# A change to a kernel

A Trainium2 kernel in raw Bass. Each change is traced through the code before it is run; then its result is given, and at the end why.

## The inputs

From the reference program:

~~~python
D_MODEL = 1024
BATCH = 1
SEQ = 512
DEPTH = 1
CHUNK = 64
QUERY_BLOCK = 2 * CHUNK
SB_HEADS = 8
SB_HEAD_DIM = 64
SB_WIDTH = SB_HEADS * SB_HEAD_DIM
CONV_GROUPS = 8
CONV_WIDTH = D_MODEL // 2
CONV_K = 3
N_BRANCHES = 2
IN_WIDTH = 3 * SB_WIDTH + 3 * CONV_WIDTH + N_BRANCHES * D_MODEL
PEER_HEADS = 8
PEER_QUERY_DIM = 256
PEER_HALF = PEER_QUERY_DIM // 2
N_KEYS = 128
N_EXPERTS = N_KEYS * N_KEYS
PEER_TOPK = 16
PEER_TOKEN_BLOCK = 128
RMS_EPS = 1e-6
kernel_name = 'hybrid_stickbreak_shortconv_peer'
_drawn_inputs = setup_inputs
def setup_inputs(seed: int = 0) -> dict:
    key = jax.random.key(seed)
    ks = jax.random.split(key, 16)
    f32 = jnp.float32
    nrm = lambda k, shape, s: jax.random.normal(k, shape, f32) * s
    return {
        'x': nrm(ks[0], (BATCH, SEQ, D_MODEL), 1.0),
        'norm_mix': 1.0 + nrm(ks[1], (DEPTH, D_MODEL), 0.02),
        'w_in': nrm(ks[2], (DEPTH, D_MODEL, IN_WIDTH), D_MODEL ** -0.5),
        'conv_w': nrm(ks[3], (DEPTH, CONV_K, 1, CONV_WIDTH), CONV_K ** -0.5),
        'conv_b': nrm(ks[4], (DEPTH, CONV_WIDTH), 0.01),
        'w_branch_a': nrm(ks[5], (DEPTH, SB_WIDTH, D_MODEL), SB_WIDTH ** -0.5),
        'w_branch_b': nrm(ks[6], (DEPTH, CONV_WIDTH, D_MODEL), CONV_WIDTH ** -0.5),
        'w_out': nrm(ks[7], (DEPTH, D_MODEL, D_MODEL), D_MODEL ** -0.5),
        'norm_ffn': 1.0 + nrm(ks[8], (DEPTH, D_MODEL), 0.02),
        'w_q': nrm(ks[9], (DEPTH, D_MODEL, PEER_HEADS * PEER_QUERY_DIM), D_MODEL ** -0.5),
        'sub_keys': nrm(ks[10], (DEPTH, PEER_HEADS, 2, N_KEYS, PEER_HALF), PEER_HALF ** -0.5),
        'expert_u': nrm(ks[11], (DEPTH, N_EXPERTS, D_MODEL), D_MODEL ** -0.5),
        'expert_v': nrm(ks[12], (DEPTH, N_EXPERTS, D_MODEL), PEER_HEADS ** -0.5),
        'final_norm': 1.0 + nrm(ks[13], (D_MODEL,), 0.02),
    }
def setup_inputs(seed=0):
    import zlib
    import numpy as np
    out = dict(_drawn_inputs(seed))
    spreads = {}
    factors = {'conv_b': 4.98, 'final_norm': 7.535, 'norm_ffn': 2.675}
    for name, (base, spread) in spreads.items():
        noise = np.random.default_rng([zlib.crc32(name.encode()), seed]).standard_normal(out[name].shape)
        drawn = base * np.exp(spread * noise) if base else spread * noise
        out[name] = __import__('jax').numpy.asarray(drawn.astype(out[name].dtype))
    for name, factor in factors.items():
        out[name] = (out[name] * factor).astype(out[name].dtype)
    return out
~~~

## The kernel

This version passes the check below. Parts that the changes do not touch are left out, as marked.

~~~python
from contextlib import ExitStack
import numpy as np
import concourse.bass as bass
from concourse import mybir
F = mybir.dt.float32
R = mybir.dt.float32r
U32 = mybir.dt.uint32
ALU = mybir.AluOpType
ACT = mybir.ActivationFunctionType
X = mybir.AxisListType.X
ds = bass.ds
P = 128
T = 512
D = 1024
NB = T // P
C = D // P
SBW = 512
CW = 512
HEADS = 8
PAIRS = HEADS // 2
HD = 64
CT = CW // P
KEYS = 128
LISTS = 16
TOPK = 16
EPS = 1e-6
NEG = -3.0e38
FAR = -1.0e30
KB = 1024
PRIMED = 1
AHEAD = 4
# ... lines 32 to 35 left out
ROW = {0: 0, 1: 512, 3: 896, 2: 1024}
ZW = 1280
DB = NB - 1
DT = DB * P
SPARSE = NB - 1
SLOTS = HEADS * TOPK
STEPS = KEYS
RING, RING_D = 5, 7
class Map:
    def __init__(self, nc, base):
        self.nc, self.base = nc, base
    def put(self, name, kb, shape, dt=F):
        return self.nc.alloc_sbuf_tensor_at(name, shape, dt, offset=self.base + int(kb * KB))
def mix_program(nc, sem, psum, m, a, acc, sT, const, u_raw, u_in, u_view, ut_full, score, rank, gain, st):
    ident, iota, tri, ones, causal, gap, vecs = (const[k] for k in (
# ... lines 51 to 65 left out
    spl = m.put("spl", 104, [P, 2, ZW], R)
    qT = m.put("qT", 172, [P, T])
    kT = m.put("kT", 174, [P, T])
    vT = m.put("vT", 176, [P, T])
    v = m.put("v", 178, [P, NB, P])
    cb = m.put("cb", 180, [P, T])
    cc = m.put("cc", 182, [P, T])
    cz = m.put("cz", 184, [P, 2 + T])
    cy = m.put("cy", 187, [P, T])
    ga = m.put("ga", 189, [P, T])
    gb = m.put("gb", 191, [P, T])
    ot = [m.put(f"ot{i}", 193 + 2 * i, [P, T]) for i in range(2)]
    keyT = m.put("keyT", 152, [P, LISTS, KEYS])
    key = m.put("key", 160, [P, LISTS, P])
    rows = m.put("rows", 197, [32, P])
    zeros = m.put("zeros", 199, [P, P])
    count = m.put("count", 199.5, [P, P], U32)
    squared = m.put("squared", 162, [P, NB, D])
    scrap = m.put("scrap", 52, [P, NB, D])
    tri_r = m.put("tri_r", 200, [P, P], R)
    ones_r = m.put("ones_r", 200.5, [P, P], R)
    ss = st[:, 0:2, :]
    var, rs, tmp = (st[:, i, :] for i in range(2, 5))
    pj = psum[0:3]
    zt = psum[3:6]
    av = psum[6]
    tp = psum[7]
    S = {n: sem(n) for n in (
        "rows_in key_in sq_done var_ready root_ready xn_ready vec_T vec_in xT_full xT_hi xT_lo "
        "vT_full v_ready z_full z_copied abs_done soft_done sp_ready sp_hi sp_lo t_full "
        "t_used arg_ready att_ready av_full av_hi av_lo cv_y cv_hi cv_lo "
        "mg_sum mg_hi mg_lo oT_full x_added sum_consts xn_more scales "
        "key_T key_ready s_full s_out gain_in consts vchain vmax conv wcol made raw_b").split()}
    raw_in = [sem(f"raw_in{i}") for i in range(3)]
    w_hi = [sem(f"w_hi{i}") for i in range(3)]
    w_lo = [sem(f"w_lo{i}") for i in range(3)]
    tile_done = [sem(f"tile_done{i}") for i in range(3)]
    taken = [sem(f"taken{i}") for i in range(3)]
    x_in = [sem(f"x_in{b}") for b in range(NB)]
    nb_ring = [psum[3], psum[5], psum[6], psum[7]]
    w_in = a["w_in"][0].rearrange("(c p) f -> p c f", p=P)
    w_q = a["w_q"][0].rearrange("(c p) f -> p c f", p=P)
    w_o = a["w_out"][0].rearrange("(c p) f -> p c f", p=P)
    w_a = a["w_branch_a"][0].rearrange("(c p) f -> p c f", p=P)
    w_b = a["w_branch_b"][0].rearrange("(c p) f -> p c f", p=P)
    L4 = 16
    def mix_sync(sp_):
        for free in (*w_lo, *(S[n] for n in ("t_used", "av_lo", "x_added", "s_out", "oT_full", "s_full"))):
            sp_.sem_inc(free, PRIMED)
        for b in range(NB):
            sp_.dma_start(acc[:, b, :], a["x"][0, b * P:(b + 1) * P, :]).then_inc(x_in[b], 16)
        def load(slot, r, src):
            sp_.wait_ge(S["consts"], 1)
            sp_.wait_ge(w_lo[slot], r + PRIMED)
            n = src.shape[1]
            sp_.dma_start(raw[slot][:, 0:n, :], src).then_inc(raw_in[slot], 16)
# ... lines 122 to 150 left out
        for out_, in_, op, fill, step, per in (
                (ident, zeros, ALU.not_equal, 1.0, -1, 1),
                (tri, ones, ALU.is_ge, 0.0, -1, 1),
                (causal, ones, ALU.is_gt, 0.0, 1, -1),
                (gap, zeros, ALU.is_gt, FAR, 1, -1)):
# ... lines 156 to 161 left out
        def split(slot, r):
            pool.wait_ge(w_hi[slot], r + 1)
            nc.gpsimd.tensor_tensor(wl[slot][:], raw[slot][:], wh[slot][:].bitcast(F),
                                    ALU.subtract).then_inc(w_lo[slot], 1)
# ... lines 166 to 174 left out
    def mix_tensor(pe):
        def chunk(out, slot, hi, lo, i, at, first, last):
            for n, (w, x) in enumerate(((wh, hi), (wh, lo), (wl, hi))):
                done = nc.tensor.matmul(out, w[slot][:, at, :], x[:, i, :],
                                        start=(first and n == 0), stop=(last and n == 2))
            return done
        def three_pass(out, slot, hi, lo, chunks, w0=0):
            for i in range(chunks):
                last = chunk(out, slot, hi, lo, i, w0 + i, i == 0, i == chunks - 1)
            return last
        def project(slot, r, hi, lo):
            pe.wait_ge(w_lo[slot], r + 1 + PRIMED)
            pe.wait_ge(taken[slot], r)
            three_pass(pj[slot][:], slot, hi, lo, C).then_inc(tile_done[slot], 1)
        def norm_transposes(c, blocks):
            for b in blocks:
                last = nc.tensor.transpose(nb_ring[c % len(nb_ring)][:, b * P:(b + 1) * P],
                                           xn[:, b, c * P:(c + 1) * P], ident[:])
            if b == NB - 1:
                last.then_inc(S["xT_full"], 1)
        def norm_project(first, r, parts):
            ring = len(nb_ring)
            for ready, more, blocks in parts[:-1]:
                pe.wait_ge(S["xn_ready"], ready)
                if more:
                    pe.wait_ge(S["xn_more"], more)
                for c in range(ring):
                    norm_transposes(c, blocks)
            pe.wait_ge(w_hi[0], r + 1)
            pe.wait_ge(taken[0], r)
            for c in range(C):
                for n, x in enumerate((xh, xl)):
                    pe.wait_ge(S[("xT_hi", "xT_lo")[n]], first + c + 1)
                    nc.tensor.matmul(pj[0][:], wh[0][:, c, :], x[:, c, :], start=(c == 0 and n == 0), stop=False)
                if c == 0:
                    ready, more, blocks = parts[-1]
                    pe.wait_ge(S["xn_ready"], ready)
                    pe.wait_ge(S["xn_more"], more)
                if c + ring < C:
                    norm_transposes(c + ring, blocks)
            pe.wait_ge(w_lo[0], r + 1 + PRIMED)
            for c in range(C):
                last = nc.tensor.matmul(pj[0][:], wl[0][:, c, :], xh[:, c, :], start=False, stop=(c == C - 1))
            last.then_inc(tile_done[0], 1)
        def scores(p, e):
            pe.wait_ge(taken[1], p * 2 + 1)
            if e == 0:
                pe.wait_ge(S["t_used"], p * 2 + PRIMED)
            else:
                pe.wait_ge(S["z_copied"], p * 2 + 1)
            h = slice(e * HD, (e + 1) * HD)
            for kb, o in ROW.items():
                last = nc.tensor.matmul(zt[o // T][:, o % T:o % T + T - kb * P], kT[h, kb * P:(kb + 1) * P],
                                        qT[h, kb * P:], start=True, stop=True)
            last.then_inc(S["z_full"], 1)
        def sums(p, e):
            pe.wait_ge(S["sp_lo"], p * 2 + e + 1)
            pe.wait_ge(S["z_copied"], p * 2 + 2)
            pe.wait_ge(S["t_used"], p * 2 + e + PRIMED)
            for kb, o in ROW.items():
                for jb in range(kb, NB):
                    for half in (sph, spl):
                        last = nc.tensor.matmul(
                            zt[o // T][:, o % T + (jb - kb) * P:o % T + T - kb * P], (tri_r if jb == kb else ones_r)[:],
                            half[:, e, ROW[jb]:ROW[jb] + T - jb * P], start=(jb == kb and half is sph),
                            stop=(jb == NB - 1 and half is spl))
            last.then_inc(S["t_full"], 1)
        def outputs(p):
            pe.wait_ge(S["av_lo"], p + PRIMED)
            pe.wait_ge(S["v_ready"], p + 1)
            for e in range(2):
                h = slice(e * HD, (e + 1) * HD)
                pe.wait_ge(S["att_ready"], p * 2 + e + 1)
                for kb in range(NB):
                    last = nc.tensor.matmul(av[h, kb * P:], v[:, kb, h], z[:, e, ROW[kb]:ROW[kb] + T - kb * P],
                                            start=(kb == 0), stop=(kb == NB - 1))
            last.then_inc(S["av_full"], 1)
        def transpose_v(p):
            pe.wait_ge(taken[2], p * 2 + 1)
            for b in range(NB):
                last = nc.tensor.transpose(tp[:, b * P:(b + 1) * P], vT[:, b * P:(b + 1) * P], ident[:])
            last.then_inc(S["vT_full"], 1)
        pe.wait_ge(S["consts"], 1)
        pe.wait_ge(S["rows_in"], 64)
        nc.tensor.transpose(pj[0][:, 0:32], rows[:, :], ident[0:32, 0:32]).then_inc(S["vec_T"], 1)
        pe.wait_ge(S["vec_in"], 1)
        norm_project(0, 0, ((2, 0, (0, 1)), (3, 1, (2, 3)), (5, 1, range(NB))))
        def pair(p, r, before=None):
            if before is not None:
                project(0, r, xh, xl)
                sums(before, 0)
            project(1, r, xh, xl)
            if before is not None:
                sums(before, 1)
            project(2, r, xh, xl)
            if before is not None:
                outputs(before)
            scores(p, 0)
            project(0, r + 1, xh, xl)
            transpose_v(p)
            scores(p, 1)
            project(1, r + 1, xh, xl)
            project(2, r + 1, xh, xl)
        pair(0, 0)
        pe.wait_ge(S["sum_consts"], 1)
        with pe.Fori(1, PAIRS) as p:
            pair(p, p * 2, before=p - 1)
        def gated(r, before=None):
            project(0, r, xh, xl)
            if before is not None:
                sums(before, 0)
            project(1, r, xh, xl)
            if before is not None:
                sums(before, 1)
                outputs(before)
            pe.wait_ge(S["av_lo"], PAIRS + PRIMED)
            pe.wait_ge(S["cv_lo"], CT)
            pe.wait_ge(w_lo[2], r + 1 + PRIMED)
            pe.wait_ge(taken[2], r)
            three_pass(pj[2][:], 2, ath, atl, 4)
            three_pass(zt[0][:], 2, cvh, cvl, 4, w0=4).then_inc(tile_done[2], 1)
        gated(PAIRS * 2, before=PAIRS - 1)
        with pe.Fori(PAIRS * 2 + 1, L4) as r:
            gated(r)
        def transpose_keys(g):
            for q in range(4):
                last = nc.tensor.transpose(zt[1 + g % 2][:, q * P:(q + 1) * P], key[:, 4 * g + q, :], ident[:])
            last.then_inc(S["key_T"], 1)
        def transpose_out(slot, i):
            pe.wait_ge(taken[slot], i + (L4 + 1))
            pe.wait_ge(S["x_added"], i * 2 + slot + PRIMED)
            for b in range(NB):
                last = nc.tensor.transpose(tp[:, b * P:(b + 1) * P], ot[slot][:, b * P:(b + 1) * P], ident[:])
            last.then_inc(S["oT_full"], 1)
        pe.wait_ge(w_lo[0], L4 + 1 + PRIMED)
        pe.wait_ge(taken[0], L4)
        pe.wait_ge(S["mg_lo"], C - 1)
        for c in range(C):
            if c == C - 1:
# ... lines 314 to 316 left out
                pe.wait_ge(S["mg_lo"], C)
            last = chunk(pj[0][:], 0, mgh, mgl, c, c, c == 0, c == C - 1)
        last.then_inc(tile_done[0], 1)
        with pe.Fori(0, C // 2 - 1) as i:
# ... lines 321 to 331 left out
        def score_list(slot, i):
            pe.wait_ge(taken[slot], i + (L4 + C // 2 + 1))
            pe.wait_ge(S["s_out"], i * 2 + PRIMED)
            at = slice(i * 2 + slot, i * 2 + slot + 1) if isinstance(i, int) else ds(i * 2 + slot, 1)
            for b in range(NB):
                last = nc.tensor.matmul(zt[slot][:, b * P:(b + 1) * P], ot[slot][:, b * P:(b + 1) * P],
                                        keyT[:, at, :], start=True, stop=True)
            last.then_inc(S["s_full"], 1)
        L5 = L4 + C // 2
        norm_project(C, L5, ((7, 3, range(NB)), (11, 3, range(NB))))
        with pe.Fori(0, LISTS // 2 - 1) as i:
            project(1, i + L5, xh, xl)
            score_list(0, i)
            project(0, i + (L5 + 1), xh, xl)
            score_list(1, i)
        pe.wait_ge(u_in[0], 16)
        for c in range(C):
            last = nc.tensor.transpose(psum[6 + c // 4][:, c % 4 * P:c % 4 * P + P], u_raw[0][:, c * P:(c + 1) * P], ident[:])
        last.then_inc(ut_full[0], 1)
        project(1, L5 + LISTS // 2 - 1, xh, xl)
        score_list(0, LISTS // 2 - 1)
        score_list(1, LISTS // 2 - 1)
    def mix_scalar(act):
        def norm_hi(first, gain):
            for c in range(C):
                act.wait_ge(S["xT_full"], first + c + 1)
                nc.scalar.activation(xh[:, c, :], nb_ring[c % 4][:], ACT.Copy,
                                     scale=vecs[:, gain + c:gain + c + 1]).then_inc(S["xT_hi"], 1)
        def copy_scores(p, e):
            act.wait_ge(S["z_full"], p * 2 + e + 1)
            for b, n in enumerate((T, T, ZW - 2 * T)):
                last = nc.scalar.activation(z[:, e, b * T:b * T + n], zt[b][:, 0:n], ACT.Copy)
            last.then_inc(S["z_copied"], 1)
        def softplus(p, e):
            act.wait_ge(S["abs_done"], p * 2 + e + 1)
            nc.scalar.activation(sp[:, e, :], sp[:, e, :], ACT.Exp, scale=-1.0).then_inc(S["soft_done"], 1)
            act.wait_ge(S["soft_done"], p * 4 + 2 * e + 1)
            nc.scalar.activation(sp[:, e, :], sp[:, e, :], ACT.Ln, bias=1.0).then_inc(S["soft_done"], 1)
        def softplus_hi(p, e):
            act.wait_ge(S["sp_ready"], p * 2 + e + 1)
            nc.scalar.activation(sph[:, e, :], sp[:, e, :], ACT.Copy).then_inc(S["sp_hi"], 1)
        def exps(p, e):
            act.wait_ge(S["arg_ready"], p * 2 + e + 1)
            nc.scalar.activation(z[:, e, :], z[:, e, :], ACT.Exp).then_inc(S["att_ready"], 1)
        def attention_hi(p):
            act.wait_ge(S["av_full"], p + 1)
            nc.scalar.activation(ath[:, ds(p, 1), :] if not isinstance(p, int) else ath[:, p:p + 1, :],
                                 av[:], ACT.Copy).then_inc(S["av_hi"], 1)
        def take(slot, r, out, func=ACT.Copy, scale=1.0):
            act.wait_ge(tile_done[slot], r + 1)
            nc.scalar.activation(out, pj[slot][:], func, scale=scale).then_inc(taken[slot], 1)
        def high(slot, r):
            act.wait_ge(raw_in[slot], r * 16 + 16)
            act.wait_ge(tile_done[slot], r)
            nc.scalar.activation(wh[slot][:], raw[slot][:], ACT.Copy).then_inc(w_hi[slot], 1)
        def both_highs(c):
            act.wait_ge(S["raw_b"], c * 16 + 16)
            high(2, c + (PAIRS + CT))
# ... lines 390 to 402 left out
        act.wait_ge(S["scales"], 2)
        nc.scalar.activation(xn[:, NB - 1, 0:T], acc[:, NB - 1, 0:T], ACT.Copy, scale=rs[:, NB - 1:NB]).then_inc(S["xn_more"], 1)
        high(0, 0)
        norm_hi(0, 0)
        high(1, 0)
        nc.scalar.preload_act_table_set("natural_log_exp_and_others")
        def conv_hi(t):
            at = slice(t, t + 1) if isinstance(t, int) else ds(t, 1)
            act.wait_ge(S["cv_y"], t + 1)
            nc.scalar.activation(cvh[:, at, :], cy[:].unsqueeze(1), ACT.Copy).then_inc(S["cv_hi"], 1)
        def pair(p, r, before=None):
            high(2, r)
            take(0, r, qT[:], scale=HD ** -0.5)
            high(0, r + 1)
            take(1, r, kT[:])
            high(1, r + 1)
            if before is not None:
                exps(before, 0)
                exps(before, 1)
            take(2, r, vT[:])
            high(2, r + 1)
            if before is not None:
                attention_hi(before)
            copy_scores(p, 0)
            take(0, r + 1, cb[:])
            high(0, r + 2)
            softplus(p, 0)
            copy_scores(p, 1)
            softplus_hi(p, 0)
            softplus(p, 1)
            softplus_hi(p, 1)
            take(1, r + 1, cc[:])
            high(1, r + 2)
            conv_hi(p)
        pair(0, 0)
        with act.Fori(1, PAIRS) as p:
            pair(p, p * 2, before=p - 1)
        R0 = PAIRS * 2
        def gated(r, c, before=None):
            both_highs(c)
            if before is not None:
                high(0, r + 1)
                exps(before, 0)
                high(1, r + 1)
                exps(before, 1)
                attention_hi(before)
                nc.scalar.preload_act_table_set("sigmoid_and_others")
                take(0, r, ga[:], ACT.Sigmoid)
                take(1, r, gb[:], ACT.Sigmoid)
            else:
                take(0, r, ga[:], ACT.Sigmoid)
                high(0, r + 1)
                take(1, r, gb[:], ACT.Sigmoid)
                high(1, r + 1)
            at = slice(c, c + 1) if isinstance(c, int) else ds(c, 1)
            act.wait_ge(S["mg_sum"], c + 1)
            nc.scalar.activation(mgh[:, at, :], ga[:].unsqueeze(1), ACT.Copy).then_inc(S["mg_hi"], 1)
            act.wait_ge(S["mg_lo"], c + 1)
        gated(R0, 0, before=PAIRS - 1)
        with act.Fori(R0 + 1, L4) as r:
            gated(r, r - R0)
        def take_keys(g):
            act.wait_ge(S["key_T"], g + 1)
            nc.scalar.activation(keyT[:, 4 * g:4 * g + 4, :], zt[1 + g % 2][:], ACT.Copy).then_inc(S["key_ready"], 1)
        take_keys(0)
        take_keys(1)
# ... lines 469 to 487 left out
        for b in range(NB // 2, NB):
            nc.scalar.activation(xn[:, b, 0:T], acc[:, b, 0:T], ACT.Copy, scale=rs[:, b:b + 1]).then_inc(S["xn_more"], 1)
        norm_hi(C, C)
        high(1, L4 + C // 2)
        def take_query(i, slot):
            act.wait_ge(S["s_full"], i * 2 + PRIMED)
            take(slot, i + (L4 + C // 2), ot[slot][:])
        def copy_list(i, slot):
            act.wait_ge(S["s_full"], i * 2 + (slot + 1 + PRIMED))
            at = slice(i * 2 + slot, i * 2 + slot + 1) if isinstance(i, int) else ds(i * 2 + slot, 1)
            nc.scalar.activation(score[:, :, at, :], zt[slot][:].rearrange("p (b o k) -> p b o k", b=NB, o=1),
                                 ACT.Copy).then_inc(S["s_out"], 1)
        take_query(0, 0)
        high(0, L4 + C // 2 + 1)
# ... lines 502 to 515 left out
        def last_list():
            take_query(L6 + 1, 1)
            copy_list(L6 + 1, 0)
            copy_list(L6 + 1, 1)
        return last_list
    def mix_vector(dve):
        done = [0]
        def chain(ins):
            done[0] += 1
            ins.then_inc(S["vchain"], 1)
            dve.wait_ge(S["vchain"], done[0])
        def scales(nth, blocks):
            va, r, t = (x[:, blocks] for x in (var, rs, tmp))
            nc.vector.tensor_scalar(va, ss[:, 0, blocks], 1.0 / D, EPS, ALU.mult, ALU.add).then_inc(S["var_ready"], 1)
            dve.wait_ge(S["root_ready"], nth)
            chain(nc.vector.reciprocal(r, r))
            chain(nc.vector.tensor_tensor(t, r, r, ALU.mult))
            chain(nc.vector.tensor_tensor(t, t, va, ALU.mult))
            chain(nc.vector.tensor_scalar(t, t, -0.5, 1.5, ALU.mult, ALU.add))
            nc.vector.tensor_tensor(r, r, t, ALU.mult).then_inc(S["scales"], 1)
            dve.wait_ge(S["scales"], nth)
        def scaled(b, columns):
            nc.vector.tensor_scalar(xn[:, b, columns], acc[:, b, columns], rs[:, b:b + 1], None,
                                    ALU.mult).then_inc(S["xn_ready"], 1)
        def squares(half, blocks, columns):
            for b in blocks:
                nc.vector.scalar_tensor_tensor(scrap[:, b, columns], acc[:, b, columns], 1.0, acc[:, b, columns], ALU.mult,
                                               ALU.mult, accum_out=ss[:, half, b:b + 1]).then_inc(S["sq_done"], 1)
        def norm_lo(first, gain):
            for c in range(C):
                dve.wait_ge(S["xT_hi"], first + c + 1)
                nc.vector.scalar_tensor_tensor(xl[:, c, :], nb_ring[c % 4][:], vecs[:, gain + c:gain + c + 1],
                                               xh[:, c, :].bitcast(F), ALU.mult,
                                               ALU.subtract).then_inc(S["xT_lo"], 1)
        chain(nc.vector.memset(cz[:, 0:2], 0.0))
        dve.wait_ge(S["vec_T"], 1)
        nc.vector.tensor_copy(vecs[:], pj[0][:, 0:32]).then_inc(S["vec_in"], 1)
        dve.wait_ge(S["vec_in"], 1)
        for g in range(2):
            dve.wait_ge(S["sq_done"], 2 * g + 2)
            scales(g + 1, slice(2 * g, 2 * g + 2))
            if g == 0:
                scaled(0, slice(0, D))
                scaled(1, slice(0, D))
            else:
                scaled(2, slice(0, T))
                scaled(2, slice(T, D))
                scaled(3, slice(T, D))
        norm_lo(0, 0)
        def take_v(p):
            dve.wait_ge(S["vT_full"], p + 1)
            nc.vector.tensor_copy(v[:], tp[:].rearrange("p (b f) -> p b f", b=NB)).then_inc(S["v_ready"], 1)
        def diagonals(x, e):
            return (x[:, e, 0:2 * T].rearrange("p (b q) -> p b q", b=2)[:, :, 0:P],
                    x[:, e, ROW[3]:ROW[3] + 2 * P].rearrange("p (b q) -> p b q", b=2))
        def wide(mask):
            return mask[:].unsqueeze(1).broadcast_to([P, 2, P])
        def magnitudes(p, e):
            dve.wait_ge(S["z_copied"], p * 2 + e + 1)
            nc.vector.scalar_tensor_tensor(sp[:, e, :], z[:, e, :], -1.0, z[:, e, :], ALU.mult,
                                           ALU.max).then_inc(S["abs_done"], 1)
        def soft(p, e):
            dve.wait_ge(S["soft_done"], p * 4 + 2 * e + 2)
            nc.vector.scalar_tensor_tensor(sp[:, e, :], z[:, e, :], 0.0, sp[:, e, :], ALU.max,
                                           ALU.add).then_inc(S["vmax"], 1)
            dve.wait_ge(S["vmax"], p * 2 + e + 1)
            for part in diagonals(sp, e):
                last = nc.vector.tensor_tensor(part, part, wide(causal), ALU.mult)
            last.then_inc(S["sp_ready"], 1)
        def soft_lo(p, e):
            dve.wait_ge(S["sp_hi"], p * 2 + e + 1)
            nc.vector.tensor_tensor(spl[:, e, :], sp[:, e, :], sph[:, e, :].bitcast(F), ALU.subtract).then_inc(S["sp_lo"], 1)
        def arguments(p):
            for e in range(2):
                dve.wait_ge(S["t_full"], p * 2 + e + 1)
                for b, n in enumerate((T, T, ZW - 2 * T)):
                    last = nc.vector.tensor_tensor(z[:, e, b * T:b * T + n], z[:, e, b * T:b * T + n],
                                                   zt[b][:, 0:n], ALU.subtract)
                last.then_inc(S["t_used"], 1)
                dve.wait_ge(S["t_used"], p * 2 + e + 1 + PRIMED)
                for part in diagonals(z, e):
                    last = nc.vector.scalar_tensor_tensor(part, part, 0.0, wide(gap), ALU.min, ALU.add)
                last.then_inc(S["arg_ready"], 1)
        def attention_lo(p):
            dve.wait_ge(S["av_hi"], p + 1)
            at = slice(p, p + 1) if isinstance(p, int) else ds(p, 1)
            nc.vector.tensor_tensor(atl[:, at, :], av[:].unsqueeze(1), ath[:, at, :].bitcast(F),
                                    ALU.subtract).then_inc(S["av_lo"], 1)
        wcol = m.put("wcol", 198.5, [P, 4])
        def convolve(t):
            def step(n, ins):
                ins.then_inc(S["conv"], 1)
                dve.wait_ge(S["conv"], t * 3 + n)
            cols = vecs[:, 16:32].rearrange("p (k t) -> p k t", k=4)
            at = slice(t, t + 1) if isinstance(t, int) else ds(t, 1)
            nc.vector.tensor_copy(wcol[:].unsqueeze(2), cols[:, :, at]).then_inc(S["wcol"], 1)
            dve.wait_ge(S["wcol"], t + 1)
            dve.wait_ge(taken[1], t * 2 + 2)
            dve.wait_ge(tile_done[2], t * 2 + 2)
            nc.vector.tensor_tensor(cz[:, 2:2 + T], pj[2][:], cc[:], ALU.mult).then_inc(taken[2], 1)
            dve.wait_ge(taken[2], t * 2 + 2)
            step(1, nc.vector.tensor_scalar(cy[:], cz[:, 2:2 + T], wcol[:, 2:3], wcol[:, 3:4], ALU.mult, ALU.add))
            step(2, nc.vector.scalar_tensor_tensor(cy[:], cz[:, 1:1 + T], wcol[:, 1:2], cy[:], ALU.mult, ALU.add))
# ... lines 619 to 623 left out
        def pair(p, before=None):
            if before is not None:
                arguments(before)
                attention_lo(before)
            magnitudes(p, 0)
            take_v(p)
            soft(p, 0)
            magnitudes(p, 1)
            soft_lo(p, 0)
            soft(p, 1)
            soft_lo(p, 1)
            convolve(p)
# ... lines 636 to 640 left out
        with dve.Fori(0, C) as c:
            dve.wait_ge(taken[1], c + (PAIRS + CT + 1))
            dve.wait_ge(tile_done[2], c + (PAIRS + CT + 1))
            nc.vector.tensor_tensor(gb[:], gb[:], zt[0][:], ALU.mult)
            nc.vector.tensor_tensor(ga[:], ga[:], pj[2][:], ALU.mult).then_inc(taken[2], 1)
            dve.wait_ge(taken[2], c + (PAIRS + CT + 1))
            nc.vector.tensor_tensor(ga[:], ga[:], gb[:], ALU.add).then_inc(S["mg_sum"], 1)
            dve.wait_ge(S["mg_hi"], c + 1)
            nc.vector.tensor_tensor(mgl[:, ds(c, 1), :], ga[:].unsqueeze(1), mgh[:, ds(c, 1), :].bitcast(F),
                                    ALU.subtract).then_inc(S["mg_lo"], 1)
        def add_out(c):
            dve.wait_ge(S["oT_full"], c + 1 + PRIMED)
            part = acc[:, :, slice(c * P, c * P + P) if isinstance(c, int) else ds(c * P, P)]
            nc.vector.tensor_tensor(part, part, tp[:].rearrange("p (b f) -> p b f", b=NB),
                                    ALU.add).then_inc(S["x_added"], 1)
        with dve.Fori(0, C - 2) as c:
            add_out(c)
        dve.wait_ge(S["x_added"], C - 2 + PRIMED)
        squares(0, range(NB), slice(0, D - 2 * P))
        add_out(C - 2)
        add_out(C - 1)
        dve.wait_ge(S["x_added"], C + PRIMED)
        squares(1, range(NB // 2), slice(D - 2 * P, D))
        dve.wait_ge(S["sq_done"], 3 * NB)
        chain(nc.vector.tensor_tensor(ss[:, 0, :], ss[:, 0, :], ss[:, 1, :], ALU.add))
        scales(3, slice(0, NB))
        for b in range(NB // 2):
            scaled(b, slice(0, T))
        for b in range(NB):
            scaled(b, slice(T, D))
        norm_lo(C, C)
        dve.wait_ge(S["gain_in"], 16)
        for h in range(HEADS - 1):
            dve.wait_ge(S["s_out"], h * 2 + 2 + PRIMED)
            for k in range(12 if h < HEADS - 2 else AHEAD):
                rank(dve, h, k)
    programs = {"sync": mix_sync, "gpsimd": mix_gpsimd, "tensor": mix_tensor, "scalar": mix_scalar, "vector": mix_vector}
    return programs, S["s_out"], tile_done[0], L4 + C // 2 + LISTS // 2
def rank_stage(nc, sem, m, score):
# ... lines 680 to 687 left out
    EACH = 33
    best8, rest8 = slice(0, 8), slice(8, 16)
    flat_c, flat_l = (t[:].rearrange("p u x y -> p u (x y)") for t in (cand, cleft))
    def rank(dve, g, k):
        if g < HEADS:
            of = [(SPARSE, g, 0), (0, g, 1)]
            both_best, both_picks = best[:, :, g, :], picks[:, :, g, :, :]
        else:
            b, h = 1 + (g - HEADS) // PAIRS, 2 * ((g - HEADS) % PAIRS)
            of = [(b, h, b - 1), (b, h + 1, b - 1)]
# ... lines 698 to 747 left out
ROUNDS = KEYS // G4 // 2
FIRST, EVERY = 12, 36
EACH_BLOCK = P // 8
BATCHES = DT // 8
def hot_step(k):
    return FIRST + EVERY * (k // EACH_BLOCK) + 2 * (k % EACH_BLOCK) + 2
HOT = {hot_step(k): k for k in range(BATCHES)}
SPREAD = {hot_step(k) + 2 + h: 2 * k + h for k in range(BATCHES) for h in range(2)}
GATHER = {hot_step(k) + 3 + h: 2 * k + h for k in range(BATCHES) for h in range(2)}
SEND = {hot_step(4 * q + 3) + 4: q for q in range(BATCHES // 4)}
AHEAD_AT = (12, 13, 14, 15, 19, 20, 22, 23)
KEYED = {SPARSE: (3, 4, 5, 6), 0: (7, 8, 9, 10)}
GATED_IN = {4: (SPARSE, 0)}
EXPS = {7: (SPARSE, 0)}
GATED_OUT = {8: SPARSE, 11: 0}
# ... lines 763 to 768 left out
KEY_STEP = {n: (b, p) for b, steps in KEYED.items() for p, n in enumerate(steps)}
IN_UP = 120
def rows_of(n):
    t = (n - FIRST - 2) % EVERY
    if n < 11 or n in KEY_STEP or n > 125:
        return 0
    if n in HOT or n in GATED_OUT or n == FIRST + 1 or n > 123:
        return 1
    if FIRST + 2 <= n < FIRST + 2 + EVERY + 24 and t < 24:
        return t % 4 // 3
    if n > FIRST + EVERY * 2 and (n % 8 == 7 or n > 117 and n % 2):
        return 1
    return 3 if FIRST < n < FIRST + EVERY * 2 and t > 32 and t < 35 else 2
def rows_done(n):
    if n < 128:
        return min(IN_UP, sum(rows_of(i) for i in range(n + 1)))
    z = n - 127
    return IN_UP + 4 * z if z <= 2 else SLOTS + (z - 2) * SLOTS // (2 * ROUNDS - 2)
def ring_plan():
    plan, users = [], {}
    for x in range(2 * SLOTS):
        k = x % RING if x < SLOTS else (x - SLOTS) % RING_D
        before = users.setdefault(k, [])
        plan.append((k, before[-1] + 1 if before else 0, len(before) + 1))
        before.append(x)
    return plan
PLAN = ring_plan()
def experts_program(nc, sem, psum, m, a, acc, sT, const, score, rank_of, gain, st, hd, gd, raw, u_in, u_view, ut_full, shared, out):
    rank, ranked, EACH, best, picks = rank_of
    scores_out, last_tile, tiles = shared
# ... lines 799 to 833 left out
    sums = [psum[:, i * T:(i + 1) * T] for i in range(2 * DB)]
# ... lines 835 to 837 left out
    S = {n: sem(n) for n in (
# ... lines 839 to 844 left out
    Z = {n: sem("d_" + n) for n in "fn_in sum_full sq root vchain normed out var added".split()}
# ... lines 846 to 850 left out
    HALF = STEPS // 2
    ORDER = {SPARSE: 0, 0: 1, 1: 2, 2: 3}
# ... lines 853 to 857 left out
        def load(r, buffers=range(4)):
            for s in buffers:
                sp_.wait_ge(ut_full[s % 2], r * 2 + s // 2)
                sp_.dma_start(raw[s][:].unsqueeze(1), uv[:, ds(r, 1), s, :]).then_inc(u_in[s], 16)
        def load_rows(s, at):
            sp_.dma_start(v_raw[s][:].rearrange("p j d -> p (j d)").unsqueeze(1), vv[:, at, :]).then_inc(v_in[s], 16)
        def load_part(s, j):
            sp_.dma_start(v_raw[s][:, j:j + 1, :], vv[:, s:s + 1, j * D:(j + 1) * D]).then_inc(v_part[s], 16)
        def send(q):
            sp_.wait_ge(S["g_sum"], 8 * q + 8 + PRIMED)
            sp_.dma_start(gd[:, :, :].rearrange("b p x -> p b x")[:, q:q + 1, :],
                          grid[:].rearrange("p j n -> p (j n)").unsqueeze(1)).then_inc(S["g_out"], 16)
        def load_acts(s, at):
            sp_.dma_start(dh[s][:].rearrange("p j t -> p (j t)").unsqueeze(1), hg[:, at, :]).then_inc(dh_in[s], 16)
        def load_gates(s, at):
            sp_.dma_start(dg[s][:].rearrange("p b j n -> p b (j n)"),
                          gv[:, :, at, :].rearrange("p b o x -> p b (o x)")).then_inc(dg_in[s], 16)
# ... lines 875 to 911 left out
        def transposes(n, q=0):
            s = n % 2
            pe.wait_ge(u_in[n % 4], q * 16 + (n // 4 * 16 + 16))
            pe.wait_ge(ut_lo[s], q * 2 + n // 2)
            for c in range(C):
                last = nc.tensor.transpose(utp[s][:, c * P:(c + 1) * P], raw[n % 4][:, c * P:(c + 1) * P], ident[:])
            last.then_inc(ut_full[s], 1)
        def products(n, q=0):
            s = n % 2
            pe.wait_ge(ut_lo[s], q * 2 + (n // 2 + 1))
            pe.wait_ge(h_done[s], q * 2 + (n // 2 + PRIMED))
            for c in range(C):
                for i, (w, x) in enumerate(((uh, xh), (uh, xl), (ul, xh))):
                    last = nc.tensor.matmul(zb[s][:, 0:DT], w[s][:, c, :], x[:, c, 0:DT],
                                            start=(c == 0 and i == 0), stop=(c == C - 1 and i == 2))
            last.then_inc(u_mm[s], 1)
        def step(n, q=0):
            transposes(n + 1, q)
            products(n, q)
        def turn(b):
            pe.wait_ge(S["sel_ready"], b + 1)
            pe.wait_ge(S["g_evac"], b * (P // 4) + PRIMED)
            for n, bank in enumerate((gp[:, 0:P], gp[:, P:2 * P], gp[:, T:T + P])):
                last = nc.tensor.transpose(bank, sel[:, ORDER[b] % 2, n, :], ident[:])
            last.then_inc(S["selT_full"], 1)
        def spread(x, q=0):
            s, half = x // 2 % 2, x % 2
            if half == 0:
                pe.wait_ge(hot_ready[s], q + (x // 4 + 1))
                pe.wait_ge(hot_hi[s], q + (x // 4 + 1))
                pe.wait_ge(hot_lo[s], q + (x // 4 + 1))
            pe.wait_ge(S["g_evac"], q * 4 + (x + PRIMED))
            for n in range(4):
                at = 4 * half + n
                last = nc.tensor.matmul(gp[:, n * 2 * P:(n + 1) * 2 * P], hot[s][:, at, 0, :],
                                        hot[s][:, at, 1:3, :].rearrange("p g k -> p (g k)"), start=True, stop=True)
            last.then_inc(g_full[s], 1)
# ... lines 949 to 989 left out
    def experts_scalar(act, last_list):
        def high(n):
            s, r = n % 2, n // 2
            act.wait_ge(ut_full[s], r + 1 + PRIMED)
            act.wait_ge(u_mm[s], r + PRIMED)
            nc.scalar.activation(uh[s][:].rearrange("p c f -> p (c f)"), utp[s], ACT.Copy).then_inc(ut_hi[s], 1)
        def gelu(n):
            s, r = n % 2, n // 2
            act.wait_ge(u_mm[s], r + 1 + PRIMED)
            act.wait_ge(h_out[s], r * 16 + PRIMED * 16)
            nc.scalar.activation(hb[s][:], zb[s][:, 0:DT], ACT.Gelu).then_inc(h_done[s], 1)
            act.wait_ge(h_done[s], r + 1 + PRIMED)
            act.dma_start(hv[:, r:r + 1, s, :], hb[s][:].unsqueeze(1)).then_inc(h_out[s], 16)
        def exps(*blocks):
            nc.scalar.preload_act_table_set("exp_and_others")
            for b in blocks:
                gates = sel[:, ORDER[b] % 2, 2, :]
                act.wait_ge(S["exp_in"], ORDER[b] + 1)
                nc.scalar.activation(gates, gates, ACT.Exp).then_inc(S["exp_out"], 1)
            nc.scalar.preload_act_table_set("gelu_and_others")
        def keep(b):
            act.wait_ge(S["selT_full"], b + 1)
            nc.scalar.activation(selT[:, :, b * P:(b + 1) * P], gp[:, 0:2 * P].rearrange("p (q t) -> p q t", q=2),
                                 ACT.Copy).then_inc(S["selT_in"], 1)
        def hi(k):
            s = k % 2
            act.wait_ge(S["hot_eq"], k + 1)
            for n in range(8):
                t = 8 * k + n
                last = nc.scalar.activation(hot[s][:, n, 1, :], hot[s][:, n, 2, :].bitcast(F), ACT.Copy,
                                            scale=gate_hi[:, t:t + 1].bitcast(F))
            last.then_inc(hot_hi[s], 1)
        def evac(x):
            k, half = x // 2, x % 2
            act.wait_ge(g_full[k % 2], k // 2 * 2 + half + 1 + PRIMED)
            if x >= 2:
                act.wait_ge(S["g_sum"], x - 1 + PRIMED)
            nc.scalar.activation(parts[half][:].rearrange("p n g k -> p (n g k)"), gp, ACT.Copy).then_inc(S["g_evac"], 1)
        def rows_hi(s, r):
            if isinstance(r, int) and r == 0:
                act.wait_ge(v_part[s], G4 * 16)
            else:
                act.wait_ge(v_in[s], r * 16)
            nc.scalar.activation(vh[s][:], v_raw[s][:], ACT.Copy).then_inc(v_hi[s], 1)
        def first_rows_hi(half, done):
            at = slice(2 * half, 2 * half + 2)
            act.wait_ge(v_part[0], G4 * 16)
            nc.scalar.activation(vh[0][:, at, :], v_raw[0][:, at, :], ACT.Copy).then_inc(done, 1)
        def weights_hi(s, r):
            act.wait_ge(w_f[s], r + 1)
            nc.scalar.activation(wh[s][:], dh[s][:], ACT.Copy).then_inc(w_hi[s], 1)
        high(0)
        last_list()
        for n in range(STEPS):
# ... lines 1044 to 1059 left out
            if n == STEPS - 2:
                act.wait_ge(ut_full[0], HALF - 1 + PRIMED)
                act.wait_ge(S["x3_ready"], 1)
                nc.scalar.activation(x3_late[:], x3, ACT.Copy).then_inc(S["x3_ready"], 1)
                weights_hi(0, 0)
        rows_hi(1, 0)
# ... lines 1066 to 1074 left out
        def norm(n, b):
            nc.scalar.activation(psum[:, 6 * T:8 * T], acc[:, b, :], ACT.Square, accum_out=ss[:, b:b + 1]).then_inc(Z["sq"], 1)
            act.wait_ge(Z["var"], n + 1)
            nc.scalar.activation(rs[:, b:b + 1], var[:, b:b + 1], ACT.Sqrt).then_inc(Z["root"], 1)
# ... lines 1079 to 1086 left out
        def fetch(x):
            k, used, _ = PLAN[x]
            if used:
                pool.wait_ge(S["row_used"], used)
            if k == 5:
                pool.wait_ge(ut_full[1], HALF + PRIMED)
            nc.gpsimd.indirect_dma_start(
                out=ring[k][:], out_offset=None, in_=tables[x // SLOTS],
                in_offset=bass.IndirectOffsetOnAxis(ap=index[:, x % SLOTS:x % SLOTS + 1], axis=0),
            ).then_inc(row_in[k], 16)
        def lo(k):
            s = k % 2
            pool.wait_ge(hot_hi[s], k // 2 + 1)
            low_ = hot[s][:, :, 2, :]
            nc.gpsimd.tensor_tensor(low_, low_.bitcast(F), gate_lo[:, 8 * k:8 * k + 8].unsqueeze(2).broadcast_to([P, 8, KEYS]),
                                    ALU.mult).then_inc(hot_lo[s], 1)
        def gather(x):
            n0 = x % 8 * 4
            pool.wait_ge(S["g_evac"], x + 1 + PRIMED)
            if x % 8 == 0 and x:
                pool.wait_ge(S["g_out"], (x // 8 + PRIMED) * 16)
            nc.gpsimd.tensor_tensor(grid[:, :, n0:n0 + 4].rearrange("p k n -> p n k"), parts[x % 2][:, :, 0, :],
                                    parts[x % 2][:, :, 1, :], ALU.add).then_inc(S["g_sum"], 1)
# ... lines 1110 to 1124 left out
        def low(n):
            s, r = n % 2, n // 2
            dve.wait_ge(ut_hi[s], r + 1)
            nc.vector.tensor_tensor(ul[s][:].rearrange("p c f -> p (c f)"), utp[s],
                                    uh[s][:].rearrange("p c f -> p (c f)").bitcast(F), ALU.subtract).then_inc(ut_lo[s], 1)
# ... lines 1130 to 1147 left out
        def address():
            dve.wait_ge(S["found"], 4)
            nc.vector.scalar_tensor_tensor(index[:], sel[:, 0, 0, :], float(KEYS), sel[:, 0, 1, :], ALU.mult,
                                           ALU.add).then_inc(S["index_ready"], 1)
        def gate_in(b):
            gates = sel[:, ORDER[b] % 2, 2, :].rearrange("p (h k) -> p h k", h=HEADS)
            of = best[:, 0 if b == SPARSE or b == 1 else 1]
            nc.vector.tensor_tensor(gates, of, of[:, :, 0:1].broadcast_to([P, HEADS, TOPK]), ALU.subtract).then_inc(S["exp_in"], 1)
# ... lines 1156 to 1170 left out
        def split_gates(b):
            cols = slice(b * P, (b + 1) * P)
            dve.wait_ge(S["selT_full"], b + 1)
            nc.vector.tensor_copy(gate_hi[:, cols], gp[:, T:T + P]).then_inc(S["gate_split"], 1)
            dve.wait_ge(S["gate_split"], 2 * b + 1)
            nc.vector.tensor_tensor(gate_lo[:, cols], gp[:, T:T + P], gate_hi[:, cols].bitcast(F), ALU.subtract).then_inc(S["gate_split"], 1)
            dve.wait_ge(S["gate_split"], 2 * b + 2)
            dve.wait_ge(S["selT_in"], b + 1)
        def one_hots(k):
            s, cols = k % 2, slice(8 * k, 8 * k + 8)
            keys_ = iota[:].unsqueeze(1).broadcast_to([P, 8, KEYS])
            dve.wait_ge(g_full[s], k // 2 * 2 + PRIMED)
            nc.vector.tensor_tensor(hot[s][:, :, 2, :], selT[:, 1, cols].unsqueeze(2).broadcast_to([P, 8, KEYS]), keys_,
                                    ALU.is_equal).then_inc(S["hot_eq"], 1)
            nc.vector.tensor_tensor(hot[s][:, :, 0, :], selT[:, 0, cols].unsqueeze(2).broadcast_to([P, 8, KEYS]), keys_,
                                    ALU.is_equal).then_inc(hot_ready[s], 1)
        def row(x):
            slot, _, uses = PLAN[x]
            at = ring[slot][:].rearrange("p (c f) -> p c f", c=C)
            k = x % SLOTS
            dve.wait_ge(row_in[slot], uses * 16)
            if x < SLOTS:
                nc.vector.scalar_tensor_tensor(at, at, 1.0, x3 if x < IN_UP else x3_late[:], ALU.mult, ALU.mult,
                                               accum_out=dots[:, k:k + 1]).then_inc(S["row_used"], 1)
            else:
                if x > SLOTS:
                    dve.wait_ge(S["row_used"], x)
                nc.vector.scalar_tensor_tensor(acc3, at, weight[:, k:k + 1], acc3, ALU.mult, ALU.add).then_inc(S["row_used"], 1)
        def rows_lo(s, r):
            dve.wait_ge(v_hi[s], r + 1)
            nc.vector.tensor_tensor(vl[s][:], v_raw[s][:], vh[s][:].bitcast(F), ALU.subtract).then_inc(v_lo[s], 1)
        def first_rows_lo(half, ready):
            at = slice(2 * half, 2 * half + 2)
            dve.wait_ge(ready, 1)
            return nc.vector.tensor_tensor(vl[0][:, at, :], v_raw[0][:, at, :], vh[0][:, at, :].bitcast(F), ALU.subtract)
        def weights_lo(s, r):
            dve.wait_ge(w_hi[s], r + 1)
            nc.vector.tensor_tensor(wl[s][:], dh[s][:], wh[s][:].bitcast(F), ALU.subtract).then_inc(w_lo[s], 1)
        def weights(s, r):
            dve.wait_ge(dh_in[s], r * 16 + 16)
            dve.wait_ge(dg_in[s], r * 16 + 16)
            w = dh[s][:].rearrange("p j (b n) -> p j b n", n=32)
            nc.vector.tensor_tensor(w, w, dg[s][:].rearrange("p b j n -> p j b n"), ALU.mult).then_inc(w_f[s], 1)
# ... lines 1214 to 1265 left out
        def chain(ins):
            done[0] += 1
            ins.then_inc(Z["vchain"], 1)
            dve.wait_ge(Z["vchain"], done[0])
        def norm_out(n, b):
            va, r, t = (x[:, b:b + 1] for x in (var, rs, tmp))
            dve.wait_ge(Z["sq"], n + 1)
            nc.vector.tensor_scalar(va, ss[:, b:b + 1], 1.0 / D, EPS, ALU.mult, ALU.add).then_inc(Z["var"], 1)
            dve.wait_ge(Z["root"], n + 1)
            chain(nc.vector.reciprocal(r, r))
            chain(nc.vector.tensor_tensor(t, r, r, ALU.mult))
            chain(nc.vector.tensor_tensor(t, t, va, ALU.mult))
            chain(nc.vector.tensor_scalar(t, t, -0.5, 1.5, ALU.mult, ALU.add))
            chain(nc.vector.tensor_tensor(r, r, t, ALU.mult))
            nc.vector.scalar_tensor_tensor(acc[:, b, :], acc[:, b, :], r, fnorm[:], ALU.mult,
                                           ALU.mult).then_inc(Z["normed"], 1)
# ... lines 1282 to 1293 left out
def layer(nc, a, out):
    ctx = ExitStack()
    with ctx:
        def sem(name):
            return ctx.enter_context(nc.semaphore(name))
        psum = ctx.enter_context(nc.psum_tensor("psum", [P, 8 * T], F))
# ... lines 1300 to 1309 left out
        hd = nc.dram_tensor("expert_act", (P, KEYS, DT), F).ap()
        gd = nc.dram_tensor("expert_gate", (DT // 32, P, KEYS * 32), F).ap()
# ... lines 1312 to 1321 left out
            def _(sp_):
                mix["sync"](sp_)
                experts["sync"](sp_)
            @block.gpsimd
            def _(pool):
                mix["gpsimd"](pool)
                experts["gpsimd"](pool)
            @block.tensor
            def _(pe):
                mix["tensor"](pe)
                experts["tensor"](pe)
            @block.scalar
            def _(act):
                last_list = mix["scalar"](act)
                experts["scalar"](act, last_list)
            @block.vector
            def _(dve):
                mix["vector"](dve)
                experts["vector"](dve)
_INS = ["x", "norm_mix", "w_in", "conv_w", "conv_b", "w_branch_a", "w_branch_b", "w_out", "norm_ffn", "w_q",
        "sub_keys", "expert_u", "expert_v", "final_norm"]
def kernel(**inputs):
# ... lines 1344 to 1347 left out
    for name in _INS:
        x = np.ascontiguousarray(inputs[name])
        arrays[f"in_{name}"] = x
        a[name] = nc.dram_tensor(f"in_{name}", x.shape, mybir.dt.from_np(x.dtype), kind="ExternalInput").ap()
    out = nc.dram_tensor("out_0", (1, T, D), F, kind="ExternalOutput").ap()
# ... lines 1353 to 1356 left out
~~~

## The check

Each version is built for the chip and then run in the instruction-level simulator with its race detector on. The run must end, and the outputs must be finite and agree with the reference within bounds. A version can fail by a data race, a semaphore race, a deadlock, NaN or inf, wrong values, a read of memory that it has not written, or a refusal by the build. The simulator fills memory that was never written with NaN and refuses most reads of bytes that still belong to an earlier tile.

## Change 1, to the kernel above

~~~diff
--- before.py
+++ after.py
@@ -90,6 +90,8 @@
     zt = psum[3:6]
     av = psum[6]
     tp = psum[7]
+    SCORE_AT = ({0: (zt[0], 0), 1: (zt[1], 0), 3: (zt[1], 3 * P), 2: (zt[2], 0)},
+                {0: (pj[2], 0), 1: (tp, 0), 3: (tp, 3 * P), 2: (pj[1], 0)})
     S = {n: sem(n) for n in (
         "rows_in key_in sq_done var_ready root_ready xn_ready vec_T vec_in xT_full xT_hi xT_lo "
         "vT_full v_ready z_full z_copied abs_done soft_done sp_ready sp_hi sp_lo t_full "
@@ -216,16 +218,18 @@
             for c in range(C):
                 last = nc.tensor.matmul(pj[0][:], wl[0][:, c, :], xh[:, c, :], start=False, stop=(c == C - 1))
             last.then_inc(tile_done[0], 1)
-        def scores(p, e):
+        def scores(p):
             pe.wait_ge(taken[1], p * 2 + 1)
-            if e == 0:
-                pe.wait_ge(S["t_used"], p * 2 + PRIMED)
-            else:
-                pe.wait_ge(S["z_copied"], p * 2 + 1)
-            h = slice(e * HD, (e + 1) * HD)
-            for kb, o in ROW.items():
-                last = nc.tensor.matmul(zt[o // T][:, o % T:o % T + T - kb * P], kT[h, kb * P:(kb + 1) * P],
-                                        qT[h, kb * P:], start=True, stop=True)
+            pe.wait_ge(taken[2], p * 2 + 1)
+            pe.wait_ge(S["t_used"], p * 2 + PRIMED)
+            if not isinstance(p, int):
+                pe.wait_ge(S["v_ready"], p)
+            for kb in (0, 1, 3, 2):
+                n = T - kb * P
+                for e in range(2):
+                    h = slice(e * HD, (e + 1) * HD)
+                    bank, at = SCORE_AT[e][kb]
+                    last = nc.tensor.matmul(bank[:, at:at + n], kT[h, kb * P:(kb + 1) * P], qT[h, kb * P:], start=True, stop=True)
             last.then_inc(S["z_full"], 1)
         def sums(p, e):
             pe.wait_ge(S["sp_lo"], p * 2 + e + 1)
@@ -269,10 +273,10 @@
             project(2, r, xh, xl)
             if before is not None:
                 outputs(before)
-            scores(p, 0)
+            scores(p)
             project(0, r + 1, xh, xl)
+            pe.wait_ge(S["z_copied"], p * 2 + 2)
             transpose_v(p)
-            scores(p, 1)
             project(1, r + 1, xh, xl)
             project(2, r + 1, xh, xl)
         pair(0, 0)
@@ -358,9 +362,10 @@
                 nc.scalar.activation(xh[:, c, :], nb_ring[c % 4][:], ACT.Copy,
                                      scale=vecs[:, gain + c:gain + c + 1]).then_inc(S["xT_hi"], 1)
         def copy_scores(p, e):
-            act.wait_ge(S["z_full"], p * 2 + e + 1)
+            act.wait_ge(S["z_full"], p + 1)
             for b, n in enumerate((T, T, ZW - 2 * T)):
-                last = nc.scalar.activation(z[:, e, b * T:b * T + n], zt[b][:, 0:n], ACT.Copy)
+                bank, at = SCORE_AT[e][(0, 1, 2)[b]]
+                last = nc.scalar.activation(z[:, e, b * T:b * T + n], bank[:, at:at + n], ACT.Copy)
             last.then_inc(S["z_copied"], 1)
         def softplus(p, e):
             act.wait_ge(S["abs_done"], p * 2 + e + 1)
@@ -424,10 +429,10 @@
             if before is not None:
                 attention_hi(before)
             copy_scores(p, 0)
+            copy_scores(p, 1)
             take(0, r + 1, cb[:])
             high(0, r + 2)
             softplus(p, 0)
-            copy_scores(p, 1)
             softplus_hi(p, 0)
             softplus(p, 1)
             softplus_hi(p, 1)
~~~

### Trace

1. The diff, in order.
   - Names: `SCORE_AT` maps half e and key block kb to a bank and column. For e=0: kb0 bank 3 at 0, kb1 bank 4 at 0, kb3 bank 4 at 384, kb2 bank 5 at 0. For e=1: bank 2 at 0, bank 7 at 0, bank 7 at 384, bank 1 at 0.
   - `scores(p)`: emits both halves interleaved, increments `z_full` once per pair, adds waits on `taken[2]` and `v_ready`, and drops the e=1 wait on `z_copied`.
   - PE `pair`: one `scores(p)`, then `project(0, r + 1)`, then `z_copied >= 2p+2`, then `transpose_v(p)`.
   - `copy_scores`: waits `z_full >= p+1` and reads through `SCORE_AT`.
   - ACT `pair`: `copy_scores(p, 1)` moves ahead of `take(0, r + 1, cb[:])`.

2. Layout. Matmul widths are 512, 384, 128, 256 for kb 0, 1, 3, 2. `ROW` places them in z at 0, 512, 896, 1024. The copy takes b=0 (512 columns of kb0's bank), b=1 (512 columns from kb1's column 0, hence kb1's 384 and kb3's 128), and b=2 (256 columns of kb2's bank). `(0, 1, 2)[b]` is b, and every `at` used there is 0. z therefore fills 0:512, 512:1024, 1024:1280, matching `ROW` for both halves. No matmul crosses its bank: 384+128 = 512.

3. Do two row tiles meet in one bank? e=0 uses rows 0-63 and e=1 rows 64-127, and adjacent matmuls may now overlap. The Trainium skill's PSUM page says that writes from different row tiles to one bank × quadrant collide. The bank sets are {3,4,5} and {2,7,1}, which are disjoint. The two writes to bank 4 are both from row tile 0 and the two to bank 7 both from row tile 64. Each has `start=True, stop=True`, so clearing the bank's bits at kb3 loses no data of kb1. `last` is e=1, kb=2; the skill's TensorE page states that matmuls complete in program order even when tiles run concurrently, so one increment covers all eight.

4. Bank 1. Its earlier content is `project(1, r)`, read by `take(1, r, kT[:])`, which brings `taken[1]` to 2p+1. Scores wait for that: 1 at p=0, 3 at p=1, 7 at p=3. The next writer is `project(1, r + 1)`, whose own wait `taken[1] >= 2p+1` is already met and would not protect the unread scores. Is it placed after another wait? Yes: `pe.wait_ge(S["z_copied"], p * 2 + 2)` stands before `transpose_v` and that project, and ACT's copies are in strict FIFO.

5. Bank 2. `project(2, r)` is read by `take(2, r, vT[:])`, making `taken[2]` 2p+1, and scores now wait for it. The previous pair's convolve read of `pj[2]` supplied the count 2p, required already by `project(2, r)`. Could convolve(p) supply the awaited 2p+1 early? It waits `tile_done[2] >= 2p+2`, which comes from `project(2, r + 1)`, later on PE. No. That project also comes behind the `z_copied` wait, so the e=1 scores in bank 2 have been copied.

6. Bank 7 at p=0. The norm ring used `psum[7]` for c=3 and c=7. Are its readers done? `norm_project` waits `xT_hi` and `xT_lo` at 8 in its c=7 step, after both ACT and DVE have read it. The same waits cover the reuse of banks 3 and 5; bank 6 is not used by scores. The int branch skipping `v_ready` loses nothing because no `take_v` exists yet.

7. Bank 7 at p=1, 2, 3. The reader is `take_v(p-1)`, which raises `v_ready` to p; the new wait asks for p. `outputs(before)` had already asked for `before + 1`, the same value. After scores, `transpose_v(p)` overwrites bank 7 behind `z_copied >= 2p+2`: 2, 4, 8 for p=0, 1, 3.

8. Banks 3, 4, 5. The prior readers are `arguments(p-1)` for e=0 and 1. `t_used` starts at PRIMED=1 and is 2p+1 after them; scores wait for exactly that: 1, 3, 7. The following `sums(p, 0)` waits `z_copied >= 2p+2`. The dropped wait `z_copied >= 2p+1` protected zt between halves; e=1 no longer writes zt, so it has no object left.

9. z in SBUF. Does the earlier `copy_scores(p, 1)` overwrite z[:,1] still in use? `outputs(p-1)` reads z on PE ahead of scores in program order, and `z_full >= p+1` follows its completion; ACT has also waited `av_full` in `attention_hi(before)`. DVE's reads in `soft(p-1, 1)` precede `sp_ready`, which ACT awaited in the previous trip, and DVE's writes in `arguments(p-1)` precede `arg_ready`, which ACT awaited in `exps`. That closes these three.

10. Counts. `z_full` gets one increment per pair: 1, 2, 3, 4, and both copies wait p+1. `z_copied` still gets two per pair, so `magnitudes(p, 0)` at 2p+1 and `magnitudes(p, 1)` at 2p+2 are right. No printed line waits elsewhere on `z_full`.

11. Deadlock, middle trip p=1, r=2. PE: project 0, sums(0,0), project 1, sums(0,1), project 2, outputs(0), scores(1). ACT: takes 0 and 1, exps of the previous pair, `take(2, 2)`, `high(2, 3)`, `attention_hi(0)`, both copies, then `take(0, 3)`. Scores need `taken[2] >= 3`, from `take(2, 2)`, which precedes ACT's wait for `z_full`. `project(0, 3)` needs `wh[0]` from `high(0, 3)`, earlier on ACT. The `z_copied >= 4` wait needs only the two copies, neither of which waits on DVE or on `project(0, 3)`. DVE's `take_v(1)` waits for `vT_full`, now behind copies that ACT reaches without `take_v(1)`; `softplus(1, 0)` needs `abs_done` from before `take_v`. No circle forms. The order of ACT's `w_hi` increments is unchanged, so the partly unprinted gpsimd program meets the same order.

12. Moved neighbours. `take(0, r + 1, cb[:])` now runs after both copies; cb's earlier reader convolve(p-1) is covered by `conv_hi(p-1)` waiting on `cv_y`, though convolve's tail is left out. While ACT reads banks 2, 7 and 1, PE writes bank 0 only and DVE touches at most bank 6 (`attention_lo`) and SBUF, so no bank conflict arises.

13. Build. Operands keep their partitions (lhsT and rhs both at `h`), outputs are fp32 in one bank with 128 partitions, and ACT may read PSUM. `SCORE_AT` follows the definitions of `pj`, `zt` and `tp`. `v_ready` compared with the loop value p has the form of the existing waits. qT and kT are rewritten only after later `tile_done` counts, which follow scores on PE.

14. Weighing. No step left a fault open. The riskiest access is e=1's use of banks 1 and 2, where `project` waits alone would allow an overwrite; `pe.wait_ge(S["z_copied"], p * 2 + 2)` closes it. The forecast is a pass.

Verdict before the run: it passes the check (chance of passing: 93 in 100).

### Result

The version passed the check. It also gave the right result on a Trainium2 chip.

## Why change 1 passed

A near version failed with a data race:

~~~text
PsumBankConflict: PSUM bank conflict (core 0): PE WRITE(psum) and the earlier PE WRITE(psum) both use PSUM bank 5, partitions 0-31, and nothing orders them: the earlier instruction is PE instruction #112 and engine PE is only synchronized with PE instructions through #105. PSUM collision: two Tensor Engine matmuls from different row tiles (stationary operands at SBUF partitions 0 and 64, tiling mode 64x128) write the same PSUM bank quadrant (partitions 0-127 and 0-127) without ordering. The PE array runs different row tiles of one tiling mode concurrently; on trn2 this is NRT error 1004 (PSUM_COLLISION) at 4 or more fp32 columns per matmul and silently wrong sums at 1-2 columns.
[cut]
~~~

From that version to this one:

~~~diff
--- before.py
+++ after.py
@@ -92,5 +92,5 @@
     tp = psum[7]
     SCORE_AT = ({0: (zt[0], 0), 1: (zt[1], 0), 3: (zt[1], 3 * P), 2: (zt[2], 0)},
-                {0: (pj[2], 0), 1: (tp, 0), 3: (tp, 3 * P), 2: (zt[2], 2 * P)})
+                {0: (pj[2], 0), 1: (tp, 0), 3: (tp, 3 * P), 2: (pj[1], 0)})
     S = {n: sem(n) for n in (
         "rows_in key_in sq_done var_ready root_ready xn_ready vec_T vec_in xT_full xT_hi xT_lo "
~~~

The easiest place to break is the interleaving in `scores(p)`. For each `kb`, the e=0 matmul (stationary rows 0-63) is followed at once by the e=1 matmul (rows 64-127). The Trainium skill's PSUM page gives the deciding rule: different row tiles must not write one PSUM bank at the same time, and software must order them.

`SCORE_AT` keeps the sets apart: e=0 uses banks 3, 4, 5 and e=1 uses 2, 7, 1.

The near version put e=1, kb=2 at `(zt[2], 2 * P)`. Its columns 256:512 were disjoint from e=0's 0:256, but both lay in bank 5, with no wait between the two matmuls. The message names bank 5 and stationary operands at SBUF partitions 0 and 64. `(pj[1], 0)` moves that write to bank 1.

The kernel before the change wrote both halves to `zt`. There `pe.wait_ge(S["z_copied"], p * 2 + 1)` held e=1 back until ACT had copied e=0.

The borrowed banks are free on entry through `taken[1]`, `taken[2]` and, for bank 7, `v_ready` from p=1 on; at p=0 that wait is skipped, and the `xT_hi` and `xT_lo` waits of `norm_project` cover bank 7. They stay intact until copied through `pe.wait_ge(S["z_copied"], p * 2 + 2)`, which stands before `transpose_v` and the later projects into banks 1 and 2. A version without that wait was not run.

The trace in hindsight. The forecast was right. Step 3 decided it: it asked whether two row tiles meet in one bank and found {3,4,5} against {2,7,1}, which is exactly where the near version differs. Steps 4 to 8 then closed entry and exit of the borrowed and old banks; their counts (2p+1 for `taken` and `t_used`, p for `v_ready`, 2p+2 for `z_copied`) recount correctly. Step 12 noted that convolve's tail is left out for the reuse of `cb`, and step 11 leaned on a partly unprinted gpsimd program. The simulator's pass leaves no doubt open on either there, and the chip run gave the right result.

To carry over. When matmuls on partitions 0-63 and 64-127 are interleaved after a wait between them is removed, list the PSUM bank of every output for each row tile. In one tiling mode, and with no wait or explicit drain between the writes, the two lists must share no bank on the same quadrant, since disjoint columns are not enough.
